# A change to a kernel

A Trainium2 kernel in raw Bass for eight cores. Each change is traced through the code before it is run; then its result is given, and at the end why.

## The inputs

From the reference program:

~~~python
D_MODEL = 1024
BATCH = 1
SEQ = 2048
DEPTH = 1
CHUNK = 64
Q_BLOCK = 128
CONV_WIDTH = 31
D_CONV = D_MODEL // 2
N_HEADS = 4
HEAD_DIM = 64
V_DIM = 2 * HEAD_DIM
D_ATTN = N_HEADS * V_DIM
D_QK = N_HEADS * 2 * HEAD_DIM
N_BRANCH = 2
EPS = 1e-6
IN_GROUPS = (2 * D_CONV, D_CONV, D_QK, D_QK, D_ATTN, D_ATTN, N_BRANCH * D_MODEL)
D_IN = 2 * D_CONV + D_CONV + 2 * D_QK + 2 * D_ATTN + N_BRANCH * D_MODEL
kernel_name = "hybrid_conformer_conv_diff_attn_gated_block"
_drawn_inputs = setup_inputs
def setup_inputs(seed: int = 0) -> dict:
    key = jax.random.key(seed)
    ks = jax.random.split(key, 17)
    n = jax.random.normal
    L = DEPTH
    return {
        "x": n(ks[0], (BATCH, SEQ, D_MODEL), jnp.float32),
        "w_in": n(ks[1], (L, D_MODEL, D_IN), jnp.float32) * D_MODEL ** -0.5,
        "conv_w": n(ks[2], (L, CONV_WIDTH, D_CONV), jnp.float32) * CONV_WIDTH ** -0.5,
        "conv_b": n(ks[3], (L, D_CONV), jnp.float32) * 0.01,
        "conv_ln_g": 1.0 + 0.05 * n(ks[4], (L, D_CONV), jnp.float32),
        "conv_ln_b": 0.01 * n(ks[5], (L, D_CONV), jnp.float32),
        "w_conv_proj": n(ks[6], (L, D_CONV, D_MODEL), jnp.float32) * D_CONV ** -0.5,
        "lambda_q1": 0.1 * n(ks[7], (L, HEAD_DIM), jnp.float32),
        "lambda_k1": 0.1 * n(ks[8], (L, HEAD_DIM), jnp.float32),
        "lambda_q2": 0.1 * n(ks[9], (L, HEAD_DIM), jnp.float32),
        "lambda_k2": 0.1 * n(ks[10], (L, HEAD_DIM), jnp.float32),
        "subln_g": 1.0 + 0.05 * n(ks[11], (L, V_DIM), jnp.float32),
        "w_attn_proj": n(ks[12], (L, D_ATTN, D_MODEL), jnp.float32) * D_ATTN ** -0.5,
        "w_out": n(ks[13], (L, D_MODEL, D_MODEL), jnp.float32) * D_MODEL ** -0.5,
        "norm_pre_g": 1.0 + 0.05 * n(ks[14], (L, D_MODEL), jnp.float32),
        "norm_post_g": 1.0 + 0.05 * n(ks[15], (L, D_MODEL), jnp.float32),
    }
def setup_inputs(seed=0):
    import zlib
    import numpy as np
    out = dict(_drawn_inputs(seed))
    spreads = {}
    factors = {'conv_b': 7.372,
     'conv_ln_b': 8.0,
     'lambda_k1': 21.696,
     'lambda_q2': 21.562,
     'lambda_k2': 40.224,
     'lambda_q1': 8.0}
    for name, (base, spread) in spreads.items():
        noise = np.random.default_rng([zlib.crc32(name.encode()), seed]).standard_normal(out[name].shape)
        drawn = base * np.exp(spread * noise) if base else spread * noise
        out[name] = __import__('jax').numpy.asarray(drawn.astype(out[name].dtype))
    for name, factor in factors.items():
        out[name] = (out[name] * factor).astype(out[name].dtype)
    return out
~~~

## The kernel

This version passes the check below. Parts that the changes do not touch are left out, as marked.

~~~python
import numpy as np
import concourse.bass as bass
from concourse import mybir
F32 = mybir.dt.float32
F32R = mybir.dt.float32r
ALU = mybir.AluOpType
ACT = mybir.ActivationFunctionType
CORES = 8
P = 128
SEQ = 2048
D_MODEL = 1024
D_CONV = 512
# ... lines 13 to 23 left out
KD = D_MODEL // P
CT = D_CONV // P
# ... lines 26 to 28 left out
OWN_T = OWN * SEG
# ... lines 30 to 33 left out
A_IN, B_IN, KEY, VALUE, Z_CONV, QUERY, Z_ATTN, GATE0, GATE1, GATE2, GATE3, CONV_OUT = range(12)
GROUPS = 12
CHUNKS = 4
CHUNK_COLS = 1024
LATE_CHUNKS = 4 + KD
GROUP_COLUMN = {A_IN: 0, B_IN: 512, Z_CONV: 1024, QUERY: 1536, KEY: 2048, VALUE: 2560, Z_ATTN: 3072,
                GATE0: 3584, GATE1: 4096, GATE2: 4608, GATE3: 5120}
STREAM = (A_IN, Z_CONV, QUERY, Z_ATTN, GATE0, GATE1, GATE2, GATE3, CONV_OUT)
# ... lines 42 to 56 left out
SMALL = CT * (TAPS + 3) + 2
# ... lines 58 to 81 left out
def middle_jobs():
# ... lines 83 to 90 left out
    jobs = [("zc", c) for c in range(CT)] + tokens(0) + [("q", c) for c in range(CT)]
# ... lines 92 to 134 left out
LAST_JOB = {A_IN: ("a", 3), B_IN: ("b", 3), Z_CONV: ("zc", 3), QUERY: ("q", CT - 1), Z_ATTN: ("za", 1),
            GATE0: ("g0", 1), GATE1: ("g1", 1), GATE2: ("g2", 1), GATE3: ("g3", 1)}
# ... lines 137 to 160 left out
def program(nc, ctx, dram):
# ... lines 162 to 172 left out
    taps = small[:, 0:CT * TAPS].rearrange("p (c t) -> p c t", c=CT)
    conv_bias, ln_gain, ln_bias = (small[:, CT * (TAPS + n):CT * (TAPS + n + 1)] for n in range(3))
# ... lines 175 to 207 left out
    own_hi = fixed("own_hi", [P, KD, OWN_T], F32R)
    own_lo = fixed("own_lo", [P, KD, OWN_T], F32R)
# ... lines 210 to 212 left out
    x_parts = mem.at("x_parts", ro, [P, X_SLOTS, 2, KD, P], F32R)
    x_raw = [mem.at(f"x_raw{u}", ro + 8 * KB * u + 4 * KB, [P, KD, P]) for u in range(X_SLOTS)]
# ... lines 215 to 226 left out
    kv_hi = [mem.at(f"kv_hi{n}", r0 + 32 * KB * n, [P, KD, BANK], F32R) for n in range(2)]
    kv_lo = [mem.at(f"kv_lo{n}", r0 + 32 * KB * n + 16 * KB, [P, KD, BANK], F32R) for n in range(2)]
    kv_raw = [mem.at(f"kv_raw{n}", r0 + 32 * KB * n + 16 * KB, [P, KD, BANK]) for n in range(2)]
# ... lines 230 to 240 left out
    own_all = mem.at("own_all", values_at, [P, KD * (OWN_T + 1)])
    norm_g, own_first = own_all[:, 0:KD], own_all[:, 0:KD + OWN_T]
    own_raw = own_all[:, KD:].rearrange("p (k n) -> p k n", k=KD)
    squared_at = values_at + 4 * KD * (OWN_T + 1)
# ... lines 245 to 254 left out
    conv_in = fixed("conv_in", [P, CT, OWN_T])
    ln_rows = mem.at("ln_rows", values_at + 16 * KB, [P, OWN, D_CONV])
    conv_out_at = place[0]
    conv_out = fixed("conv_out", [P, CT, OWN * P])
    conv_lo = mem.at("conv_lo", conv_out_at, [P, CT, OWN * P], F32R)
    z_conv_at = place[0]
    z_conv = fixed("z_conv", [P, CT, OWN * P])
    conv_hi = mem.at("conv_hi", z_conv_at, [P, CT, OWN * P], F32R)
# ... lines 263 to 269 left out
        half = 8 * KB * (s % 2)
# ... lines 271 to 275 left out
    late_hi = [mem.at(f"late_hi{n}", at[0], [P, D_MODEL], F32R) for n, at in enumerate(late_at)]
    late_lo = [mem.at(f"late_lo{n}", at[1], [P, D_MODEL], F32R) for n, at in enumerate(late_at)]
    late_raw = [mem.at(f"late_raw{n}", at[1], [P, D_MODEL]) for n, at in enumerate(late_at)]
    attn_hi = mem.at("attn_hi", ro + 16 * KB, [P, OWN, CT, P], F32R)
    attn_lo = mem.at("attn_lo", ro + 20 * KB, [P, OWN, CT, P], F32R)
    mixed_at = [q_parts_at, values_at + 24 * KB]
    mixed = [mem.at(f"mixed{i}", at, [P, D_MODEL]) for i, at in enumerate(mixed_at)]
    gate_back = mem.at("gate_back", distance_at, [P, OWN, D_MODEL])
    conv_back = mem.at("conv_back", r0 + 32 * KB, [P, OWN, D_MODEL])
    x_own = mem.at("x_own", values_at, [P, OWN, D_MODEL])
    post_g = mem.at("post_g", q_raw_at, [P, D_MODEL])
    mixed_parts_at = [r0 + 48 * KB, values_at + 8 * KB]
    mixed_hi = [mem.at(f"mixed_hi{i}", at, [P, KD, P], F32R) for i, at in enumerate(mixed_parts_at)]
    mixed_lo = [mem.at(f"mixed_lo{i}", at + 4 * KB, [P, KD, P], F32R) for i, at in enumerate(mixed_parts_at)]
    gained = mem.at("gained", values_at + 16 * KB, [P, OWN, D_MODEL])
    squares = mem.at("squares", r0 + 16 * KB, [P, OWN, 2, BANK])
    banks = ctx.enter_context(nc.psum_tensor("banks", [P, BANKS, BANK], F32))
    def sem(name):
        return ctx.enter_context(nc.semaphore(name))
    filled = [sem(f"filled{b}") for b in range(BANKS)]
    drained = [sem(f"drained{b}") for b in range(BANKS)]
# ... lines 297 to 303 stand in the diff
    w_hi_ready, w_lo_ready, w_used = sem("w_hi_ready"), sem("w_lo_ready"), sem("w_used")
    b_loaded = [sem(f"b_loaded{j}") for j in range(CHUNKS)]
    b_hi_ready, b_lo_ready = sem("b_hi_ready"), sem("b_lo_ready")
    kv_loaded = [[sem(f"kv_loaded{n}{j}") for j in range(CHUNKS)] for n in range(2)]
    kv_hi_ready = [sem(f"kv_hi_ready{n}") for n in range(2)]
    kv_lo_ready = [sem(f"kv_lo_ready{n}") for n in range(2)]
    rows_loaded = [sem("rows_loaded_early"), sem("rows_loaded_late0"), sem("rows_loaded_late1")]
    own_mean_ready, own_rstd_ready, diag_ready = sem("own_mean_ready"), sem("own_rstd_ready"), sem("diag_ready")
    ssq_ready, mean_sq_ready = sem("ssq_ready"), sem("mean_sq_ready")
    rstd_ready, value_scale_ready = sem("rstd_ready"), sem("value_scale_ready")
    b_sigmoid, conv_in_ready, conv_step, z_silu = sem("b_sigmoid"), sem("conv_in_ready"), sem("conv_step"), sem("z_silu")
    ln_step, ln_var_ready, ln_rstd_ready = sem("ln_step"), sem("ln_var_ready"), sem("ln_rstd_ready")
    conv_act, conv_hi_ready, conv_lo_ready = sem("conv_act"), sem("conv_hi_ready"), sem("conv_lo_ready")
    sub_gain_set, attn_gate_set = sem("sub_gain_set"), sem("attn_gate_set")
    gate_spilled = [sem(f"gate_spilled{n}") for n in range(4)]
    gate_c_loaded, conv_spilled = sem("gate_c_loaded"), sem("conv_spilled")
    lam_step, lam_exp = sem("lam_step"), sem("lam_exp")
    x_loaded = [sem(f"x_loaded{u}") for u in range(X_SLOTS)]
    rstd_stored, rstd_loaded = sem("rstd_stored"), sem("rstd_loaded")
    kt_hi_ready, kt_lo_ready = sem("kt_hi_ready"), sem("kt_lo_ready")
    x_hi_ready, x_lo_ready = sem("x_hi_ready"), sem("x_lo_ready")
# ... lines 325 to 343 left out
    def wait_filled(engine, job):
        b, count = PLACE[job]
        engine.wait_ge(filled[b], count)
    def wait_drained(engine, job):
        b, count = PLACE[job]
        engine.wait_ge(drained[b], count)
    def drains(job):
        return drained[PLACE[job][0]]
    def wait_late_split(engine, chunk):
        engine.wait_ge(late_lo_ready, chunk + 1)
    def wait_used(engine, n):
        group, j = STREAM[n // CHUNKS], n % CHUNKS
        if j == CHUNKS - 1:
            wait_filled(engine, LAST_JOB[group])
        else:
            engine.wait_ge(w_used, (CHUNKS - 1) * (n // CHUNKS) + j + 1)
    def x_high(t):
        return x_parts[:, SLOT[t], 0, :, :]
    def x_low(t):
        return x_parts[:, SLOT[t], 1, :, :]
    def wait_x(engine, ready, t):
        engine.wait_ge(ready, LOAD_ORDER.index(t) + 1)
    def column_turn(g, h):
        return N_HEADS * (g - 1) + h
    def group_columns(g):
# ... lines 369 to 374 stand in the diff
        return 0 if t < EARLY_ROWS else 1 + (t - EARLY_ROWS) % 2
    def rows_tile(t):
        return rows_early if t < EARLY_ROWS else rows_late[(t - EARLY_ROWS) % 2]
    block = ctx.enter_context(nc.Block())
    @block.sync
    def _(sp):
        def load_halves(j):
            for half in range(2):
                part = slice(half * BANK, (half + 1) * BANK)
                sp.dma_start(w_raw[j][:, part], dram["w_early"][CHUNKS * A_IN + j, :, part])\
                    .then_inc((half_loaded[j], w_loaded[j])[half], 16)
        def load_constants():
            sp.dma_start(small_all[:, :], dram["small"]).then_inc(const_loaded, 16)
            wait_filled(sp, ("b", CT - 1))
            sp.dma_start(lam_in[:, :, :].rearrange("p n d -> p (n d)"), dram["lambdas"]).then_inc(lam_loaded, 16)
        def load_stream(group, chunks=range(CHUNKS)):
            for j in chunks:
                n = stream_at(group, j)
                if n >= RING:
                    wait_used(sp, ring_before(n))
                sp.dma_start(w_raw[ring_slot(n)][:, :], dram["w_early"][CHUNKS * group + j, :, :])\
                    .then_inc(w_loaded[ring_slot(n)], 16)
# ... lines 397 to 412 left out
        def load_rows(t):
            if t == 0:
                sp.wait_ge(summed_step, 2 * CHUNKS - 1)
                sp.wait_ge(own_lo_ready, KD)
            elif t < EARLY_ROWS:
                sp.wait_ge(ssq_ready, t)
            elif t < EARLY_ROWS + 2:
                wait_filled(sp, ("yc", OWN - 1, 1))
            else:
                sp.wait_ge(ssq_ready, t - 1)
            sp.dma_start(rows_tile(t)[:, :], dram["x_rows"][t, :, :]).then_inc(rows_loaded[rows_slot(t)], 16)
# ... lines 424 to 436 left out
        for j in range(CHUNKS):
            load_halves(j)
        for j in range(CHUNKS):
            load_b(j)
        load_stream(Z_CONV)
        load_x(0)
        for j in range(CHUNKS):
            load_kv(0, j)
        load_rows(0)
        for j in range(CHUNKS):
            load_kv(1, j)
        load_constants()
        load_x(1)
        load_rows(1)
        load_stream(QUERY)
        load_rows(2)
        load_x(2)
        load_rows(3)
        load_stream(Z_ATTN)
        load_rows(4)
# ... lines 457 to 468 stand in the diff
        spill_gates(2)
        load_stream(CONV_OUT, (1,))
        load_x(7)
        for t in (4, 5, 6):
            load_x(t)
        load_stream(CONV_OUT, (2, 3))
        spill_gates(3)
        load_x(10)
        sp.wait_ge(ssq_ready, EARLY_ROWS)
        for n in range(2):
            sp.wait_ge(gate_spilled[n], 16)
            if n == 0:
                sp.wait_ge(gate_spilled[3], 16)
            sp.dma_start(gate_c[:, :, n * BANK:(n + 1) * BANK], dram["gate_spill"][n]).then_inc(gate_c_loaded, 16)
        turn_rstd(1)
        load_x(11)
        load_rows(8)
        load_rows(9)
        for i in range(OWN):
            for half in range(2):
# ... lines 489 to 491 left out
        load_rows(10)
        load_x(9)
        load_rows(11)
        load_x(14)
        load_rows(12)
        load_x(15)
        turn_rstd(2)
        for t in (13, 14, 15):
            load_rows(t)
# ... lines 501 to 547 left out
            wait_drained(sp, job)
        for n in range(2):
            sp.wait_ge(gate_spilled[2 + n], 16)
        wait_filled(sp, ("p_t", STEPS - 2, key_blocks(STEPS - 2) - 1))
        sp.wait_ge(conv_spilled, 16)
        load_back(0)
        for n in range(LATE_CHUNKS - 2, LATE_CHUNKS):
            load_late(n)
        load_back(1)
        wait_filled(sp, ("pv", STEPS - 1))
        sp.dma_start(x_own[:, :, :], dram["own_rows"].rearrange("i p d -> p i d")).then_inc(x_own_loaded, 16)
        for i in range(OWN):
            for half in range(2):
                sp.wait_ge(y_ready, 2 * i + half + 1)
                cols = slice(half * BANK, (half + 1) * BANK)
                sp.dma_start(dram["y"][i, :, cols], gained[:, i, cols]).then_inc(y_stored, 16)
        sp.wait_ge(y_stored, 16 * OWN * 2)
    @block.scalar
    def _(act):
        def split_own(k):
            act.wait_ge(own_loaded[k], 16)
            nc.scalar.activation(own_hi[:, k, :], own_raw[:, k, :], ACT.Copy, scale=norm_g[:, k:k + 1])\
                .then_inc(own_hi_ready, 1)
        def square_own(j):
            if j >= 2:
                act.wait_ge(summed_step, 2 * (j - 2) + 1)
            nc.scalar.activation(squared[j % 2][:, :, :], own_raw[:, 2 * j:2 * j + 2, :], ACT.Square)\
                .then_inc(squared_ready, 1)
        def split_half(j, half):
            part = slice(half * BANK, (half + 1) * BANK)
            act.wait_ge((half_loaded[j], w_loaded[j])[half], 16)
            nc.scalar.copy(w_hi[j][:, part], w_raw[j][:, part]).then_inc((half_hi_ready, w_hi_ready)[half], 1)
        def split_w(group, chunks=range(CHUNKS)):
            for j in chunks:
                n = stream_at(group, j)
                slot = ring_slot(n)
                act.wait_ge(w_loaded[slot], 16 * ring_turn(n))
                nc.scalar.copy(w_hi[slot][:, :], w_raw[slot][:, :]).then_inc(w_hi_ready, 1)
        def split_b(j):
            act.wait_ge(b_loaded[j], 16)
            nc.scalar.copy(b_hi[j][:, :], b_raw[j][:, :]).then_inc(b_hi_ready, 1)
        def split_kv(n, j):
            act.wait_ge(kv_loaded[n][j], 16)
            for k in (2 * j, 2 * j + 1):
                nc.scalar.activation(kv_hi[n][:, k, :], kv_raw[n][:, k, :], ACT.Copy, scale=norm_g[:, k:k + 1])\
                    .then_inc(kv_hi_ready[n], 1)
        def split_x(t):
            act.wait_ge(x_loaded[SLOT[t]], 16 * turn_in_slot(t))
            nc.scalar.copy(x_high(t), x_raw[SLOT[t]][:, :, :]).then_inc(x_hi_ready, 1)
        def measure(t):
            turn = t + 1 if t < EARLY_ROWS else (t - EARLY_ROWS) // 2 + 1
            act.wait_ge(rows_loaded[rows_slot(t)], 16 * turn)
            nc.scalar.activation(rows_tile(t)[:, :], rows_tile(t)[:, :], ACT.Square, accum_out=ssq[:, t:t + 1])\
                .then_inc(ssq_ready, 1)
# ... lines 602 to 612 left out
        def conv_swish():
            act.wait_ge(const_loaded, 16)
            for i in range(OWN):
                job = ("conv_back", i)
                wait_filled(act, job)
                for c in range(CT):
# ... lines 619 to 635 left out
            n = column_turn(g, h)
            wait_drained(act, ("kt", g, h))
            for m in range(MAPS):
                rows = slice(m * HEAD_DIM, (m + 1) * HEAD_DIM)
                nc.scalar.copy(keys[rows, h, m, group_columns(g)], k_rows[rows, n % 2, :]).then_inc(kt_hi_ready, 1)
        def turn_norms(g):
            wait_filled(act, ("r_t", g))
            if g == 1:
                act.wait_ge(q_scaled, N_HEADS)
            else:
                act.wait_ge(rstd_stored, 16 * (g - 1))
            nc.scalar.copy(rstd_turned[0:GROUP, :], bank(("r_t", g))[0:GROUP, 0:P]).then_inc(drains(("r_t", g)), 1)
        def split_query():
            act.wait_ge(q_scaled, N_HEADS)
            wait_filled(act, ("v", 11))
            nc.scalar.copy(q_hi[:, :, :], q_raw[:, :, :]).then_inc(q_hi_ready, 1)
        act.dma_start(own_first, dram["own_first"]).then_inc(own_loaded[0], 16)
        act.dma_start(own_raw[:, 1, :], dram["own_cols"][:, 1, :]).then_inc(own_loaded[1], 16)
        act.wait_ge(const_set, 1)
        nc.scalar.activation(coef[:, 0, :], ones[:, 0:2], ACT.Copy)
        for k in range(2, KD):
# ... lines 657 to 663 stand in the diff
        split_b(0)
        split_b(1)
        square_own(2)
        split_b(2)
        split_b(3)
        square_own(3)
        split_w(Z_CONV, (0,))
        wait_filled(act, ("rstd",))
        nc.scalar.copy(rstd_cols[:, :], bank(("rstd",))[:, 0:OWN_T]).then_inc(drains(("rstd",)), 1)
        split_w(Z_CONV, (1, 2, 3))
        split_x(0)
        split_kv(0, 0)
        split_kv(0, 1)
        split_kv(0, 2)
        split_kv(0, 3)
        sigmoid_b(0)
        measure(0)
        split_kv(1, 0)
        sigmoid_b(1)
        split_kv(1, 1)
        sigmoid_b(2)
        split_kv(1, 2)
        split_kv(1, 3)
        sigmoid_b(3)
        measure(1)
        for c in range(CT):
            wait_drained(act, ("zc", c))
        nc.scalar.activation(z_conv[:, :, :], z_conv[:, :, :], ACT.Silu).then_inc(z_silu, 1)
        scale_keys(0)
        split_w(QUERY, (0, 1))
        act.wait_ge(lam_step, 2)
# ... lines 695 to 704 stand in the diff
        for h in range(N_HEADS):
            wait_filled(act, ("q", h))
            nc.scalar.activation(q_raw[:, h, :], bank(("q", h))[:, 0:OWN * P], ACT.Copy, scale=Q_SCALE / slope(h))\
                .then_inc(drains(("q", h)), 1)
        split_w(Z_ATTN, (2, 3))
        measure(4)
# ... lines 711 to 731 stand in the diff
        split_w(CONV_OUT, (0,))
        gates_out(3)
        split_w(CONV_OUT, (1,))
        split_x(7)
        split_x(4)
        scale_keys(2)
        split_x(5)
        split_x(6)
        split_w(CONV_OUT, (2,))
        split_keys(2)
        turn_norms(1)
        split_w(CONV_OUT, (3,))
        scale_keys(3)
        split_keys(3)
        split_columns(1, 0)
        split_columns(1, 1)
        conv_swish()
        nc.scalar.activation(coef[:, 0, :], ones[:, 0:2], ACT.Exp)
        act.wait_ge(conv_act, 1)
        nc.scalar.copy(conv_hi[:, :, :], conv_out[:, :, :]).then_inc(conv_hi_ready, 1)
# ... lines 752 to 755 left out
        measure(8)
        measure(9)
        split_x(8)
        measure(10)
        split_x(9)
        measure(11)
        split_x(14)
        measure(12)
        split_x(15)
        turn_norms(2)
        measure(13)
        split_columns(2, 0)
        measure(14)
        split_columns(2, 1)
        measure(15)
# ... lines 771 to 842 left out
        for half in range(2):
            square_rows(1, half)
    @block.gpsimd
    def _(pool):
# ... lines 847 to 858 left out
        for j in range(HALO_TILES):
            nc.gpsimd.tensor_scalar(diag[0:HALO_ROWS, j, :], ident[0:HALO_ROWS, 0:HALO_ROWS],
                                    halo_rstd[0:HALO_ROWS, j:j + 1], 1.0, ALU.mult, ALU.mult).then_inc(diag_ready, 1)
# ... lines 862 to 864 left out
        nc.gpsimd.tensor_scalar(sub_gain[:, :], sub_gain[:, :], 1.0 - LAMBDA_INIT, 1.0, ALU.mult, ALU.mult)\
            .then_inc(sub_gain_set, 1)
        def make_rstd(t):
            pool.wait_ge(ssq_ready, t + 1)
            nc.gpsimd.tensor_scalar(mean_sq[:, t:t + 1], ssq[:, t:t + 1], 1.0 / D_MODEL, EPS, ALU.mult, ALU.add)\
# ... lines 870 to 876 left out
            nc.gpsimd.tensor_scalar(value_scale[:, t:t + 1], rstd[:, t:t + 1], lam[:, 8:9], 1.0, ALU.mult, ALU.mult)\
# ... lines 878 to 888 left out
        nc.gpsimd.tensor_tensor(rows, rows, sub_gain[:, :].unsqueeze(1).broadcast_to([P, OWN * N_HEADS, P]),
                                ALU.mult).then_inc(attn_gate_set, 1)
# ... lines 891 to 896 left out
        def make_out_rstd(s):
# ... lines 898 to 900 left out
            nc.gpsimd.tensor_scalar(o_eps[:, s:s + 1], row_sum[:, s, 0:1], row_sum[:, s, 0:1], lam[:, 9:10],
                                    ALU.mult, ALU.mult).then_inc(o_step, 1)
            pool.wait_ge(o_step, 2 * s + 1)
            nc.gpsimd.tensor_scalar(o_var[:, s:s + 1], o_ssq[:, s:s + 1], 1.0 / P, o_eps[:, s:s + 1],
                                    ALU.mult, ALU.add).then_inc(o_step, 1)
            pool.wait_ge(o_step, 2 * (s + 1))
            nc.gpsimd.tensor_tensor(o_rstd[:, s:s + 1], o_var[:, s:s + 1], minus_half[:, 0:1], ALU.pow)\
                .then_inc(o_rstd_ready, 1)
        for s in range(2, STEPS):
            if s >= 3:
                make_out_rstd(s - 3)
        make_out_rstd(STEPS - 3)
        make_out_rstd(STEPS - 2)
        make_out_rstd(STEPS - 1)
        for i in range(OWN):
            pool.wait_ge(out_step, i + 1)
            nc.gpsimd.tensor_tensor(out_rstd[:, i:i + 1], out_var[:, i:i + 1], minus_half[:, 0:1], ALU.pow)\
                .then_inc(out_rstd_ready, 1)
    @block.vector
    def _(dve):
        def subtract_high(out, raw, high, signal):
            nc.vector.tensor_tensor(out, raw, high.bitcast(F32), ALU.subtract).then_inc(signal, 1)
        def split_w(group, chunks=range(CHUNKS)):
            for j in chunks:
                n = stream_at(group, j)
                dve.wait_ge(w_hi_ready, n + 1)
# ... lines 927 to 933 stand in the diff
        def add_squares(j):
            dve.wait_ge(squared_ready, j + 1)
            pair = squared[j % 2]
            if j == 0:
                nc.vector.tensor_tensor(summed[:, 0:OWN_T], pair[:, 0, :], pair[:, 1, :], ALU.add).then_inc(summed_step, 1)
                return
            nc.vector.tensor_tensor(pair[:, 0, :], pair[:, 0, :], pair[:, 1, :], ALU.add).then_inc(summed_step, 1)
            dve.wait_ge(summed_step, 2 * j)
            nc.vector.tensor_tensor(summed[:, 0:OWN_T], summed[:, 0:OWN_T], pair[:, 0, :], ALU.add)\
                .then_inc(summed_step, 1)
        def split_b(j):
            dve.wait_ge(b_hi_ready, j + 1)
            subtract_high(b_lo[j][:, :], b_raw[j][:, :], b_hi[j][:, :], b_lo_ready)
        def split_kv(n, j):
            for k in (2 * j, 2 * j + 1):
                dve.wait_ge(kv_hi_ready[n], k + 1)
                nc.vector.scalar_tensor_tensor(out=kv_lo[n][:, k, :], in0=kv_raw[n][:, k, :], scalar=norm_g[:, k:k + 1],
                                               in1=kv_hi[n][:, k, :].bitcast(F32), op0=ALU.mult, op1=ALU.subtract)\
                    .then_inc(kv_lo_ready[n], 1)
        def split_x(t):
            wait_x(dve, x_hi_ready, t)
            subtract_high(x_low(t), x_raw[SLOT[t]][:, :, :], x_high(t), x_lo_ready)
        def drain_a(c):
            wait_filled(dve, ("a", c))
            nc.vector.tensor_tensor(conv_in[:, c, :], bank(("a", c))[:, 0:OWN_T], rstd_cols[:, :], ALU.mult)\
                .then_inc(drains(("a", c)), 1)
        def drain_b(c):
# ... lines 961 to 963 left out
            nc.vector.tensor_tensor(b_rows[:, c % 2, :], bank(("b", c))[:, 0:OWN_T], rstd_cols[:, :], ALU.mult)\
                .then_inc(drains(("b", c)), 1)
        def gate_in(c):
            dve.wait_ge(b_sigmoid, c + 1)
            wait_drained(dve, ("a", c))
            nc.vector.tensor_tensor(conv_in[:, c, :], conv_in[:, c, :], b_rows[:, c % 2, :], ALU.mult)\
                .then_inc(conv_in_ready, 1)
        def drain_z(c):
# ... lines 972 to 974 left out
            nc.vector.tensor_tensor(z_conv[:, c, :].rearrange("p (i n) -> p i n", i=OWN),
                                    bank(job)[:, 0:OWN * P].rearrange("p (i n) -> p i n", i=OWN), cols, ALU.mult)\
                .then_inc(drains(job), 1)
        def conv_taps(first, end):
            for tap in range(first, end):
                for c in range(CT):
                    src = conv_in[:, c, :].rearrange("p (i n) -> p i n", i=OWN)[:, :, tap:tap + P]
                    dst = conv_out[:, c, :].rearrange("p (i n) -> p i n", i=OWN)
                    if tap == 0:
                        dve.wait_ge(conv_in_ready, c + 1)
                        nc.vector.tensor_scalar(dst, src, taps[:, c, 0:1], conv_bias[:, c:c + 1], ALU.mult, ALU.add)\
                            .then_inc(conv_step, 1)
                        continue
                    dve.wait_ge(conv_step, CT * (tap - 1) + c + 1)
                    nc.vector.scalar_tensor_tensor(out=dst, in0=src, scalar=taps[:, c, tap:tap + 1], in1=dst,
                                                   op0=ALU.mult, op1=ALU.add).then_inc(conv_step, 1)
        def scale_values(t):
# ... lines 992 to 997 left out
            nc.vector.tensor_scalar(values[:, t, :], bank(("v", t)), value_scale[:, t:t + 1], None, ALU.mult)\
# ... lines 999 to 1008 left out
        def layer_rows(i):
            job = ("conv_t", i)
            dve.wait_ge(ln_rstd_ready, i + 1)
            nc.vector.tensor_scalar(ln_rows[:, i, :], bank(job), ln_moments[:, i, 0:1], ln_rstd[:, i:i + 1],
                                    ALU.subtract, ALU.mult).then_inc(drains(job), 1)
        def gate_conv(i, half):
# ... lines 1015 to 1018 left out
            nc.vector.tensor_tensor(gate_c[:, i, cols], bank(job), gate_c[:, i, cols], ALU.mult)\
# ... lines 1020 to 1030 left out
        def scale_columns(g, h):
# ... lines 1032 to 1038 left out
            nc.vector.tensor_tensor(k_rows[:, n % 2, :], bank(job), rstd_all[:, :], ALU.mult).then_inc(drains(job), 1)
# ... lines 1040 to 1048 left out
        def scale_query(h):
# ... lines 1050 to 1052 left out
            nc.vector.tensor_tensor(rows, rows, cols, ALU.mult).then_inc(q_scaled, 1)
# ... lines 1054 to 1069 left out
        def negate_max(s):
            for m in range(MAPS):
                wait_drained(dve, ("s", s, key_blocks(s) // PAIR - 1, m))
            nc.vector.tensor_scalar(neg_max[:, s % 2, :], row_max[:, s % 2, key_blocks(s) // PAIR - 1, :],
                                    -slope(step_head(s)), None, ALU.mult).then_inc(max_ready, 1)
# ... lines 1075 to 1077 left out
        def set_coefficient(s):
            dve.wait_ge(coef_step, 2 * s + 1)
            nc.vector.tensor_scalar(coef[:, s, 1:2], row_sum[:, s, 0:1], coef[:, s, 0:1], neg_lambda,
                                    ALU.mult, ALU.mult).then_inc(coef_step, 1)
        def subtract_maps(s):
# ... lines 1083 to 1085 left out
            for b in range(key_blocks(s) // PAIR):
                part = slice(b * PAIR * BANK, (b + 1) * PAIR * BANK)
                nc.vector.scalar_tensor_tensor(out=probs[s][:, part], in0=scores[:, s % 2, 1, part],
                                               scalar=coef[:, s, 1:2], in1=scores[:, s % 2, 0, part],
                                               op0=ALU.mult, op1=ALU.add).then_inc(probs_ready, 1)
        def gate_out(s):
# ... lines 1092 to 1094 left out
            nc.vector.scalar_tensor_tensor(out=attn_gate[:, i, cols], in0=bank(job)[:, 0:P], scalar=o_rstd[:, s:s + 1],
                                           in1=attn_gate[:, i, cols], op0=ALU.mult, op1=ALU.mult)\
# ... lines 1097 to 1108 left out
        def mix(i, half):
# ... lines 1110 to 1112 left out
            nc.vector.tensor_tensor(mixed[i][:, cols], bank(job), gate_back[:, i, cols], ALU.mult)\
# ... lines 1114 to 1117 left out
        def apply_gain(i, half):
# ... lines 1119 to 1121 left out
            nc.vector.tensor_tensor(gained[:, i, cols], bank(job), post_g[:, cols], ALU.mult)\
                .then_inc(gained_ready, 1)
        def finish_rows(i):
# ... lines 1125 to 1129 left out
            nc.vector.tensor_scalar(out_var[:, i:i + 1], out_ssq[:, i, 1:2], out_sum[:, i:i + 1], 1.0 / D_MODEL,
                                    ALU.add, ALU.mult).then_inc(out_step, 1)
            apply_gain(i, 1)
            dve.wait_ge(out_rstd_ready, i + 1)
            for half in range(2):
                cols = slice(half * BANK, (half + 1) * BANK)
                dve.wait_ge(gained_ready, 2 * i + half + 1)
                nc.vector.scalar_tensor_tensor(out=gained[:, i, cols], in0=gained[:, i, cols],
                                               scalar=out_rstd[:, i:i + 1], in1=x_own[:, i, cols],
                                               op0=ALU.mult, op1=ALU.add).then_inc(y_ready, 1)
        def set_distance(b):
# ... lines 1141 to 1146 left out
            nc.vector.tensor_scalar(masks[:, :], part, position[:, 1:2], MASKED, ALU.is_ge, ALU.mult)\
# ... lines 1148 to 1151 left out
            nc.vector.scalar_tensor_tensor(out=part, in0=part, scalar=-1.0, in1=part, op0=ALU.mult, op1=ALU.min)\
# ... lines 1153 to 1161 left out
        for j in range(CHUNKS):
            split_own(2 * j)
            split_own(2 * j + 1)
# ... lines 1165 to 1175 left out
        nc.vector.tensor_scalar(halo_mean[0:HALO_ROWS, :], sums[0:HALO_ROWS, 0:HALO_TILES], 1.0 / D_MODEL, EPS,
                                ALU.mult, ALU.add).then_inc(own_mean_ready, 1)
        done = nc.vector.tensor_scalar(own_mean[:, :], sums[:, HALO_TILES:HALO_TILES + OWN], 1.0 / D_MODEL, EPS,
                                       ALU.mult, ALU.add)
# ... lines 1180 to 1185 left out
        for c in range(CT):
# ... lines 1187 to 1205 left out
        for c in range(CT):
            drain_z(c)
        neg_lambda = lam[:, 5:6]
        dve.wait_ge(const_loaded, 16)
        conv_taps(0, 2)
        dve.wait_ge(lam_loaded, 16)
        for j in range(2):
            nc.vector.tensor_tensor_reduce(out=lam_prod[:, j, :], in0=lam_in[:, 2 * j, :], in1=lam_in[:, 2 * j + 1, :],
                                           scale=1.0, scalar=0.0, op0=ALU.mult, op1=ALU.add,
                                           accum_out=lam[:, j:j + 1]).then_inc(lam_step, 1)
        split_w(QUERY, (0, 1))
        dve.wait_ge(lam_exp, 2)
        nc.vector.tensor_tensor(lam[:, 4:5], lam[:, 3:4], lam[:, 2:3], ALU.subtract).then_inc(lam_step, 1)
        dve.wait_ge(lam_step, 3)
        nc.vector.tensor_scalar(lam[:, 5:6], lam[:, 4:5], -LAMBDA_INIT, None, ALU.add).then_inc(lam_step, 1)
        dve.wait_ge(lam_step, 4)
        nc.vector.tensor_scalar(lam[:, 6:7], lam[:, 5:6], -1.0, 1.0, ALU.mult, ALU.max).then_inc(lam_step, 1)
        dve.wait_ge(lam_step, 5)
        nc.vector.tensor_tensor(lam[:, 7:8], lam[:, 6:7], lam[:, 5:6], ALU.max).then_inc(lam_step, 1)
        dve.wait_ge(lam_step, 6)
        nc.vector.reciprocal(lam[:, 8:9], lam[:, 7:8]).then_inc(lam_step, 1)
        dve.wait_ge(lam_step, 7)
        nc.vector.tensor_scalar(lam[:, 9:10], lam[:, 8:9], lam[:, 8:9], EPS, ALU.mult, ALU.mult).then_inc(lam_step, 1)
        dve.wait_ge(lam_step, 8)
# ... lines 1230 to 1237 stand in the diff
        split_w(Z_ATTN, (0, 1))
        conv_taps(9, 10)
        split_w(Z_ATTN, (2, 3))
        conv_taps(10, 12)
        split_w(GATE0, (0,))
        conv_taps(12, 13)
        scale_values(1)
        split_keys(1)
        split_w(GATE0, (1,))
        split_x(3)
        split_w(GATE0, (2,))
        conv_taps(13, 15)
        split_w(GATE0, (3,))
        split_w(GATE1, (0,))
        conv_taps(15, 17)
        split_w(GATE1, (1,))
        conv_taps(17, 18)
        split_w(GATE1, (2, 3))
        conv_taps(18, 19)
        split_w(GATE2, (0,))
        conv_taps(19, 20)
# ... lines 1259 to 1292 left out
        nc.vector.tensor_tensor(conv_out[:, :, :], conv_out[:, :, :], z_conv[:, :, :], ALU.mult)\
# ... lines 1294 to 1398 left out
    def _(pe):
# ... lines 1400 to 1404 left out
                pe.wait_ge(drained[b + 1], USED_BEFORE_SEAM[b + 1])
            if job[0] in ("p_t", "ya", "out") and b in (1, 3):
                wait_drained(pe, scores_of(STEPS - 1)[-2 if b == 1 else -1])
            return bank(job)
        def fills(last, job):
            last.then_inc(filled[PLACE[job][0]], 1)
        def three(out, high, low, w_high, w_low, first, last):
            for part, (a, w) in enumerate(((high, w_high), (low, w_high), (high, w_low))):
                done = nc.tensor.matmul(out, a, w, start=first and part == 0, stop=last and part == 2)
            return done
        def wait_w(group, j):
            pe.wait_ge(w_lo_ready, stream_at(group, j) + 1)
        def channels(slot, k, c):
            cols = slice((k % 2) * BANK + c * P, (k % 2) * BANK + (c + 1) * P)
            return w_hi[slot][:, cols], w_lo[slot][:, cols]
        pe.wait_ge(const_set, 1)
        for _ in range(IDLE_PRODUCTS):
            nc.tensor.matmul(banks[:, FIRST_FREE, 0:P], ones[:, :], ones[:, :], start=True, stop=True)
        outs = [claim(("a", c))[:, 0:OWN_T] for c in range(CT)]
        for j in range(CHUNKS):
# ... lines 1425 to 1431 stand in the diff
                else:
                    wait_w(A_IN, j)
                for c in range(CT):
                    wh, wl = channels(ring_slot(stream_at(A_IN, j)), k, c)
                    last = k == KD - 1 and part == 2
                    done = nc.tensor.matmul(outs[c], wl if part == 2 else wh,
                                            own_lo[:, k, :] if part == 1 else own_hi[:, k, :],
                                            start=k == 0 and part == 0, stop=last)
                    if last:
                        fills(done, ("a", c))
            if j < CHUNKS - 1:
                done.then_inc(w_used, 1)
        def sum_squares():
            out = claim(("ssq",))
            pe.wait_ge(const_set, 2)
            pe.wait_ge(summed_step, 2 * CHUNKS - 1)
            for j in range(HALO_TILES):
                nc.tensor.matmul(out[0:HALO_ROWS, j:j + 1], summed[:, j * HALO_ROWS:(j + 1) * HALO_ROWS], ones[:, 0:1],
                                 start=True, stop=True)
            for i in range(OWN):
                done = nc.tensor.matmul(out[:, HALO_TILES + i:HALO_TILES + i + 1], summed[:, own_cols(i)], ones[:, 0:1],
                                        start=True, stop=True)
            fills(done, ("ssq",))
        def spread_rstd():
            out = claim(("rstd",))
            pe.wait_ge(diag_ready, HALO_TILES)
            done = nc.tensor.matmul(out[:, 0:HALO_TILES * HALO_ROWS], ones[0:HALO_ROWS, :],
                                    diag[0:HALO_ROWS, :, :].rearrange("p j n -> p (j n)"), start=True, stop=True)
            fills(done, ("rstd",))
        def second_input(c, out, k_tiles):
            for k in k_tiles:
                pe.wait_ge(b_lo_ready, k // 2 + 1)
                cols = slice((k % 2) * BANK + c * P, (k % 2) * BANK + (c + 1) * P)
                done = three(out, b_hi[k // 2][:, cols], b_lo[k // 2][:, cols], own_hi[:, k, :], own_lo[:, k, :],
                             k == 0, k == KD - 1)
            if k_tiles[-1] == KD - 1:
                fills(done, ("b", c))
        outs = [claim(("b", c))[:, 0:OWN_T] for c in range(CT - 1)]
# ... lines 1470 to 1480 stand in the diff
            for j, source in enumerate(sources):
                done = nc.tensor.transpose(out[:, j * width:(j + 1) * width], source, ident[:, :])
            fills(done, job)
        def token_rows(kind, t):
            n = ("k", "v").index(kind)
            wait_x(pe, x_lo_ready, t)
            out = claim((kind, t))
            for k in range(KD):
                pe.wait_ge(kv_lo_ready[n], k + 1)
                done = three(out, x_high(t)[:, k, :], x_low(t)[:, k, :], kv_hi[n][:, k, :], kv_lo[n][:, k, :],
                             k == 0, k == KD - 1)
            fills(done, (kind, t))
        def turn_keys(t):
            wait_drained(pe, ("k", t))
            pe.wait_ge(const_set, 4)
            turn(("k_t", t), [k_rows[:, t % 2, h * P:(h + 1) * P] for h in range(N_HEADS)])
        def key_columns(g, h):
            for t in range(GROUP * g, GROUP * (g + 1)):
                wait_x(pe, x_lo_ready, t)
            out = claim(("kt", g, h))
            cols = slice(h * P, (h + 1) * P)
            slots = x_parts[:, :, :, :, :].rearrange("p (a b) y k n -> p a b y k n", b=2)
            picked = slice(0, 3, 2) if g == 2 else slice(0, 2)
            for k in range(KD):
                high, low = slots[:, picked, :, 0, k, :], slots[:, picked, :, 1, k, :]
                for part, (w, x) in enumerate(((kv_hi[0], high), (kv_hi[0], low), (kv_lo[0], high))):
                    done = nc.tensor.matmul(out.rearrange("p (a b n) -> p a b n", a=2, b=2), w[:, k, cols], x,
                                            start=k == 0 and part == 0, stop=k == KD - 1 and part == 2)
# ... lines 1509 to 1518 left out
        def own_channels(kind, group):
            outs = [claim((kind, c)) for c in range(CT)]
            for j in range(CHUNKS):
                wait_w(group, j)
                for c in range(CT):
                    for k in (2 * j, 2 * j + 1):
                        own = [part[:, k, :].rearrange("p (i n) -> p i n", i=OWN)[:, :, PAD:SEG]
                               for part in (own_hi, own_lo)]
                        done = three(outs[c][:, 0:OWN * P].rearrange("p (i n) -> p i n", i=OWN),
                                     *channels(ring_slot(stream_at(group, j)), k, c), *own, k == 0, k == KD - 1)
# ... lines 1529 to 1532 left out
        def own_rows(kind, group):
            outs = [claim((kind, i)) for i in range(OWN)]
            for j in range(CHUNKS):
                wait_w(group, j)
                slot = ring_slot(stream_at(group, j))
                for i in range(OWN):
                    for k in (2 * j, 2 * j + 1):
                        cols = slice((k % 2) * BANK, (k % 2 + 1) * BANK)
                        done = three(outs[i], own_hi[:, k, own_cols(i)], own_lo[:, k, own_cols(i)],
                                     w_hi[slot][:, cols], w_lo[slot][:, cols], k == 0, k == KD - 1)
# ... lines 1543 to 1546 left out
        def conv_out_rows():
            pe.wait_ge(conv_lo_ready, 1)
            for i in range(OWN):
                for half in range(2):
                    out = claim(("yc", i, half))
                    for c in range(CT):
# ... lines 1553 to 1556 left out
                        done = three(out, conv_hi[:, c, own], conv_lo[:, c, own], w_hi[slot][:, cols],
                                     w_lo[slot][:, cols], c == 0, c == CT - 1)
# ... lines 1559 to 1561 left out
        own_channels("q", QUERY)
        tokens(1)
        own_rows("za", Z_ATTN)
        own_rows("g0", GATE0)
        own_rows("g1", GATE1)
# ... lines 1567 to 1571 left out
        pe.wait_ge(conv_step, TAPS * CT)
        for i in range(OWN):
            turn(("conv_t", i), [conv_out[:, c, i * P:(i + 1) * P] for c in range(CT)])
        key_columns(1, 0)
        key_columns(1, 1)
        for i in range(OWN):
            wait_drained(pe, ("conv_t", i))
            turn(("conv_back", i), [ln_rows[:, i, c * P:(c + 1) * P] for c in range(CT)])
# ... lines 1580 to 1640 left out
        def project_mixed(i, half, k_tiles):
            job = ("out", i, half)
            out = claim(job) if k_tiles[0] == 0 else bank(job)
            for k in k_tiles:
# ... lines 1645 to 1647 left out
                done = three(out, mixed_hi[i][:, k, :], mixed_lo[i][:, k, :], *late(CHUNKS + k, half),
                             k == 0, k == KD - 1)
            if k_tiles[-1] == KD - 1:
# ... lines 1651 to 1676 left out
        project_mixed(0, 0, range(KD))
# ... lines 1678 to 1681 left out
        project_mixed(0, 1, range(2, KD // 2))
        turn_mixed(1)
        project_mixed(0, 1, range(KD // 2, KD))
        for half in range(2):
            project_mixed(1, half, range(KD))
def kernel(x, w_in, conv_w, conv_b, conv_ln_g, conv_ln_b, w_conv_proj, lambda_q1, lambda_k1, lambda_q2,
# ... lines 1688 to 1703 left out
    shared = {
# ... lines 1705 to 1707 left out
        "x_cols": np.ascontiguousarray(rows.reshape(TILES, P, KD, P).transpose(0, 3, 2, 1)).reshape(TILES, P, D_MODEL),
# ... lines 1709 to 1712 left out
    taps = np.ascontiguousarray(conv_w[0].T.reshape(CT, P, TAPS).transpose(1, 0, 2)).reshape(P, CT * TAPS)
    padded = np.concatenate([np.zeros((PAD, D_MODEL), rows.dtype), rows])
    in_maps = []
    for core in range(CORES):
# ... lines 1717 to 1720 left out
        own_cols = np.ascontiguousarray(own.reshape(OWN_T, KD, P).transpose(2, 1, 0))
# ... lines 1722 to 1740 left out
~~~

## The check

Each version is built for the chip and then run in the instruction-level simulator with its race detector on. The run must end, and the outputs must be finite and agree with the reference within bounds. A version can fail by a data race, a semaphore race, a deadlock, NaN or inf, wrong values, a read of memory that it has not written, or a refusal by the build. The simulator fills memory that was never written with NaN and refuses most reads of bytes that still belong to an earlier tile.

## Change 1, to the kernel above

~~~diff
--- before.py
+++ after.py
@@ -297,7 +297,7 @@
     lam_loaded = sem("lam_loaded")
     const_loaded, const_set, masks_step = sem("const_loaded"), sem("const_set"), sem("masks_step")
     own_loaded = [sem(f"own_loaded{k}") for k in range(KD)]
-    own_hi_ready, own_lo_ready = sem("own_hi_ready"), sem("own_lo_ready")
+    first_hi_ready, own_hi_ready, own_lo_ready = sem("first_hi_ready"), sem("own_hi_ready"), sem("own_lo_ready")
     squared_ready, summed_step = sem("squared_ready"), sem("summed_step")
     half_loaded, half_hi_ready = [sem(f"half_loaded{j}") for j in range(CHUNKS)], sem("half_hi_ready")
     w_loaded = [sem(f"w_loaded{u}") for u in range(RING)]
@@ -369,6 +369,11 @@
         return slice(GROUP * P * g, GROUP * P * (g + 1))
     def spread_turn(s):
         return 16 * 4 * MAPS * (s // 2 + 1)
+    def wait_own_high(engine, k):
+        if k < 2:
+            engine.wait_ge(first_hi_ready, k + 1)
+        else:
+            engine.wait_ge(own_hi_ready, k - 1)
     def own_cols(i):
         return slice(i * SEG + PAD, (i + 1) * SEG)
     def rows_slot(t):
@@ -457,12 +462,14 @@
         load_stream(GATE0, (0,))
         load_rows(5)
         load_x(3)
-        load_stream(GATE0, (1, 2, 3))
-        load_stream(GATE1)
+        load_stream(GATE0, (1,))
         load_rows(6)
+        load_stream(GATE0, (2, 3))
+        load_stream(GATE1, (0,))
+        load_rows(7)
+        load_stream(GATE1, (1, 2, 3))
         spill_gates(0)
         load_stream(GATE2)
-        load_rows(7)
         spill_gates(1)
         load_stream(GATE3)
         load_stream(CONV_OUT, (0,))
@@ -657,7 +664,8 @@
             act.dma_start(own_raw[:, k, :], dram["own_cols"][:, k, :]).then_inc(own_loaded[k], 16)
         for j in range(CHUNKS):
             for half in range(2):
-                split_own(2 * j + half)
+                if j >= 1:
+                    split_own(2 * j + half)
                 split_half(j, half)
             if j < 2:
                 square_own(j)
@@ -695,10 +703,10 @@
         for j in range(2):
             nc.scalar.activation(lam[:, 2 + j:3 + j], lam[:, j:j + 1], ACT.Exp).then_inc(lam_exp, 1)
         split_keys(0)
+        split_w(QUERY, (2, 3))
         split_x(1)
         measure(2)
         act.wait_ge(own_rstd_ready, 2)
-        split_w(QUERY, (2, 3))
         split_x(2)
         measure(3)
         split_w(Z_ATTN, (0, 1))
@@ -711,21 +719,22 @@
         scale_keys(1)
         split_w(GATE0, (0,))
         split_keys(1)
+        measure(5)
         split_w(GATE0, (1,))
         split_x(3)
-        measure(5)
         split_w(GATE0, (2,))
         for i in range(OWN):
             project_out(("za", i), i, attn_gate[:, i, :], ACT.Silu)
+        measure(6)
         split_w(GATE0, (3,))
         split_w(GATE1, (0, 1))
         gates_out(0)
-        split_w(GATE1, (2, 3))
-        measure(6)
+        split_w(GATE1, (2,))
+        measure(7)
+        split_w(GATE1, (3,))
         split_w(GATE2, (0, 1))
         gates_out(1)
         split_w(GATE2, (2, 3))
-        measure(7)
         split_w(GATE3, (0, 1))
         gates_out(2)
         split_w(GATE3, (2, 3))
@@ -927,7 +936,11 @@
                 slot = ring_slot(n)
                 subtract_high(w_lo[slot][:, :], w_raw[slot][:, :], w_hi[slot][:, :], w_lo_ready)
         def split_own(k):
-            dve.wait_ge(own_hi_ready, k + 1)
+            if k < 2:
+                dve.wait_ge(own_loaded[k], 16)
+                nc.vector.tensor_scalar(own_hi[:, k, :], own_raw[:, k, :], norm_g[:, k:k + 1], None, ALU.mult)\
+                    .then_inc(first_hi_ready, 1)
+            wait_own_high(dve, k)
             nc.vector.scalar_tensor_tensor(out=own_lo[:, k, :], in0=own_raw[:, k, :], scalar=norm_g[:, k:k + 1],
                                            in1=own_hi[:, k, :].bitcast(F32), op0=ALU.mult, op1=ALU.subtract)\
                 .then_inc(own_lo_ready, 1)
@@ -1230,8 +1243,8 @@
         nc.vector.tensor_scalar(lam[:, 9:10], lam[:, 9:10], 1e-30, None, ALU.max).then_inc(lam_step, 1)
         scale_values(0)
         split_keys(0)
+        split_w(QUERY, (2, 3))
         split_x(1)
-        split_w(QUERY, (2, 3))
         conv_taps(2, 6)
         split_x(2)
         conv_taps(6, 9)
@@ -1425,7 +1438,7 @@
             first, second = 2 * j, 2 * j + 1
             for k, part in ((first, 0), (first, 1), (second, 0), (second, 1), (first, 2), (second, 2)):
                 if part == 0:
-                    pe.wait_ge(own_hi_ready, k + 1)
+                    wait_own_high(pe, k)
                     pe.wait_ge((half_hi_ready, w_hi_ready)[k % 2], j + 1)
                 elif part == 1:
                     pe.wait_ge(own_lo_ready, k + 1)
@@ -1470,11 +1483,9 @@
         for j in range(CHUNKS):
             if j == CHUNKS - 1:
                 sum_squares()
-            for c in range(2):
+            for c in range(CT - 1):
                 second_input(c, outs[c], (2 * j, 2 * j + 1))
-        second_input(2, outs[2], range(KD // 2))
         spread_rstd()
-        second_input(2, outs[2], range(KD // 2, KD))
         second_input(3, claim(("b", 3))[:, 0:OWN_T], range(KD))
         def turn(job, sources, width=P):
             out = claim(job)
~~~

### Trace

**1. The diff, hunk by hunk.**
- Semaphores: `first_hi_ready` is new, next to `own_hi_ready` and `own_lo_ready`.
- `wait_own_high(engine, k)`: `first_hi_ready` at k + 1 for k < 2, otherwise `own_hi_ready` at k - 1.
- SP: `load_rows(6)` and `load_rows(7)` are issued earlier, between GATE0 and GATE1 chunks.
- ACT start: `split_own(0)` and `split_own(1)` are dropped. `split_half` and `square_own` stay.
- ACT: `split_w(QUERY, (2, 3))` moves ahead of `split_x(1)`.
- ACT: `measure(5)`, `measure(6)` and `measure(7)` move earlier.
- DVE `split_own`: for k < 2 it waits on `own_loaded[k]` and writes `own_hi[:, k, :]`.
- DVE: `split_w(QUERY, (2, 3))` moves ahead of `split_x(1)`.
- PE: the first products wait through `wait_own_high`.
- PE: the second inputs for c = 0, 1, 2 run together, and `spread_rstd()` comes after all three.

**2. Counts of the new semaphores.** DVE increments `first_hi_ready` at k = 0 and k = 1, giving 1 and 2, and the waits are k + 1 = 1 and 2. ACT now increments `own_hi_ready` for k = 2..7, giving 1..6. The waits are k - 1: 1 at k = 2, 3 at k = 4, 6 at k = 7. These agree. Each semaphore has a single incrementing engine. Any user of `own_hi_ready` in left-out lines cannot be judged.

**3. The new DVE instruction.** `tensor_scalar(own_hi[:, k, :], own_raw[:, k, :], norm_g[:, k:k + 1], None, ALU.mult)` has SBUF operands and a [P, 1] scalar, the same form as `scale_values`. At k = 0 it waits for `own_loaded[0]`, which belongs to `own_first`; that transfer covers `own_all[:, 0:KD + OWN_T]`, so both `norm_g` and tile 0 have landed. At k = 1 it also waits for `own_loaded[1]`. The following `scalar_tensor_tensor` reads `own_hi` on the same engine, where the Trainium skill's Vector page says the DRAIN after every DVE op does not make a read-after-write safe. `wait_own_high(dve, k)` supplies the wait, so DVE is ordered.

**4. What ACT lost with the removed calls.** ACT's `split_own(k)` contained two things: the copy and `act.wait_ge(own_loaded[k], 16)`. Question: did anything after it on ACT rely on that wait? ACT's start now runs as follows:
- DMA `own_first` with `.then_inc(own_loaded[0], 16)`
- DMA `own_raw[:, 1, :]` with `.then_inc(own_loaded[1], 16)`
- `act.wait_ge(const_set, 1)`, then a copy from `ones`
- DMAs for k = 2..7
- j = 0, half 0: `split_half(0, 0)`, which waits on `half_loaded[0]`
- j = 0, half 1: `split_half(0, 1)`, which waits on `w_loaded[0]`
- `square_own(0)`.

`square_own(0)` has a wait only `if j >= 2`. It reads `own_raw[:, 0:2, :]`, which is tiles 0 and 1, written by exactly the two DMAs that increment `own_loaded[0]` and `own_loaded[1]`. Previously the two `split_own` calls waited for both before this read. Now no printed ACT wait names either semaphore.

**5. Can another wait order it indirectly?** The DMAs were started from ACT's own queue, but issue does not mean landed: the skill's DMA page makes the completion semaphore at its full increment the only ordering. `half_loaded[0]` and `w_loaded[0]` count SP's transfers of `w_raw[0]`, which say nothing about another queue's DMAs. `const_set` at 1 gates constants such as `ones`; its producer is left out, and the printed uses tie it only to constants. PE waits on it before its idle products as well. `squared_ready` and `summed_step` are met only after this read. The lines 657 to 663 are entirely within the diff, so no wait is hidden between the DMAs and `square_own(0)`. The write of `own_raw` tiles 0 and 1 and the ACT read are unordered.

**6. A second read to look at.** At j = 1, ACT's `split_own(2)` waits for `own_loaded[2]` only, then uses `scale=norm_g[:, 2:3]`. `norm_g` is `own_all[:, 0:KD]`, brought by `own_first` under `own_loaded[0]`. ACT never waited for that by this point. `add_squares(0)` on DVE is reached after DVE's own waits, but ACT first waits on `summed_step` in `square_own(2)`, later than this read. So no wait on `own_loaded[0]` stands before the gain read of k = 2.

**7. The row loads: a cycle?** `load_rows(6)` waits for `ssq_ready` at 6, which is `measure(5)`. That now sits after `split_w(GATE0, (0,))` and `split_keys(1)`, whose chunk is loaded before `load_rows(5)`. `load_rows(7)` needs `measure(6)`, which comes after `split_w(GATE0, (2,))` and the `za` outputs; GATE0 chunk 2 is issued before `load_rows(7)`. `measure(7)` follows `split_w(GATE1, (2,))`, and SP issues that chunk after `load_rows(7)`, with no need of `measure(7)`. No cycle appears in the printed lines. The early tile is still guarded by the previous square: load t waits for t squares, and `measure(t)` waits for 16(t + 1).

**8. The QUERY move.** ACT and DVE both put chunks 2 and 3 before `split_x(1)`, and `w_hi_ready` keeps stream order 10, 11 after 8, 9. SP issues `load_x(1)`, `load_rows(1)`, then QUERY. QUERY's ring waits depend on uses by A_IN or Z_CONV products, which come before x tile 1 in PE's `jobs` list ("zc" first). Slot details are left out, but nothing printed closes a cycle.

**9. The PE order.** Outputs for c = 0..2 were already claimed together. c = 2 now takes k = 0..7 in pairs, with start at k = 0 and stop at k = 7, and fills once. `spread_rstd` waits for `diag_ready`, produced through `sum_squares()`, which still precedes it. The b = 3 claim stays last. The sums are unchanged.

**10. Weighing.** The missing wait is on every schedule: nothing orders the DMAs into `own_raw` tiles 0 and 1 with ACT's `square_own(0)`. The weight halves arriving may well come after these loads in time, so values may even be right, but a race detector looks for ordering. A read of bytes not yet landed is possible only if the load is late. The forecast is a data race at `square_own(0)`, met at the start of the kernel.

Verdict before the run: it fails with a data race (chance of passing: 4 in 100).

### Result

The version failed with a data race.

~~~text
RaceCondition: Single-core race (core 0)
READ(own_all_133) without proper synchronization with prior op WRITE(own_all_133) that updates own_loaded0 to 16, but this READ only waited on own_loaded0 >= 0. The prior op is SDMA packets on HWDGE queue of Activation (qActDynamicHW) engines 0,1,2,3,4,5,6,7,8,9,10,11,12,13,14,15 (#0 on engine 0).
Prior Instruction I-534 : ACT DMACopy out=[dt.float32@own_all_133_set:[[2536, 128], [1, 324]]] in=[dt.float32@own_first_set:[[324, 128], [1, 324]]] queue=qActDynamicHW mode=Copy oob_is_err=True cce_op=AluOpType.bypass single_packet=False ant_dge_precooked=True  update:S[own_loaded0]+=16
Current Instruction I-548 : ACT Activation out=[dt.float32@squared0_134_set:[[632, 128], [1, 632]]] in=[dt.float32@own_all_133_set+8:[[2536, 128], [1, 632]], 0, 1, 0] func=ActivationFunctionType.Square  update:S[squared_ready]++1
~~~

## Trying a fix

Step 4 found this fault: I-548 is `square_own(0)` reading `own_all_133`, which I-534 fills under `own_loaded0`, seen only at 0, not 16. Waits in `square_own(0)` for both loads cover its two tiles and the later gain read at k = 2.

~~~diff
--- before.py
+++ after.py
@@ -577,4 +577,7 @@
                 .then_inc(own_hi_ready, 1)
         def square_own(j):
+            if j == 0:
+                for k in range(2):
+                    act.wait_ge(own_loaded[k], 16)
             if j >= 2:
                 act.wait_ge(summed_step, 2 * (j - 2) + 1)
~~~

Each of the two semaphores gets 16 from one DMA issued earlier by ACT itself, so the waits can be met and close no cycle. They stand before `split_own(2)`, hence before every ACT read of `norm_g`. Tiles 2 and 3 keep their own waits. What could still show is a fault hidden behind the first: the moved row loads, the PE order, or a left-out user of `own_hi_ready`. The printed lines show none, so a pass is likely. Chance of passing: 88 in 100.

The patched version passed the check.

The run confirms that the two waits in `square_own(0)` cure the fault in the simulator; the patched version was not run on a chip. They add no order beyond what the reads of tiles 0 and 1 need, and the whole change is kept. The waits could also stand in the start loop before `square_own(0)`. The run tested the moved row loads and the PE order only together, so neither is proven alone.

## Why change 1 failed

The Trainium skill's DMA page lets only the full completion increment show that data has landed; issue from ACT's own queue does not. Before the change, ACT's `split_own(0)` and `split_own(1)` held the waits that protected the square and the later gain reads. Their replacements stand on DVE and do not hold ACT. A chip could be harmed as well: a late load would put stale bytes into the sum of squares (not run).

The trace in hindsight. The forecast was right. Step 4 decided it, by listing the waits that left with the removed calls. The message names only the load under `own_loaded[0]`; that the same read lacked a wait for tile 1, under `own_loaded[1]`, follows from the code. Step 5 left one doubt, the left-out producer of `const_set`; the message settles it, since ACT had only `own_loaded0 >= 0`. The gain read at k = 2, in step 6, is not named by the message; in the patched version the wait on `own_loaded[0]` in `square_own(0)` also stands before it. Steps 2, 7 and 8 leaned on left-out lines for other users and ring slots; the patched version keeps those edits and passes the check.

To carry over. When work that begins with a DMA wait moves to another engine, list the later reads on the old engine that relied on that wait, including shared data such as `norm_g`, and find the wait that now covers each.
